# Spreading the last activation-preparation job over more slots of the gate/up loop, and issuing the attention table loads from the GpSimd queue

A Trainium2 kernel in Tile, reviewed for correctness before it was run.

## The reference

~~~python
import math
import jax, jax.numpy as jnp
from jax import lax
import numpy as np
D_MODEL = 2048
BATCH = 1
SEQ = 256
DEPTH = 2
ROPE_THETA = 10000.0
NORM_EPS = 1e-6
RET_HEADS = 8
RET_DK = D_MODEL // 32
RET_DV = D_MODEL // 16
RET_CHUNK = 128
CONV_WIDTH = D_MODEL // 2
CONV_K = 3
DIFF_HEADS = 8
DIFF_HEAD_DIM = D_MODEL // (2 * DIFF_HEADS)
ATTN_BLOCK = 128
FFN_HIDDEN = -(-8 * D_MODEL // (3 * 256)) * 256
RET_QK = RET_HEADS * RET_DK
RET_V = RET_HEADS * RET_DV
HYB_IN = 2 * RET_QK + 2 * RET_V + 3 * CONV_WIDTH
HYB_CAT = RET_V + CONV_WIDTH
DIFF_QKV = 2 * DIFF_HEADS * 2 * DIFF_HEAD_DIM + DIFF_HEADS * 2 * DIFF_HEAD_DIM
DIFF_CAT = DIFF_HEADS * 2 * DIFF_HEAD_DIM
N_EVEN = (DEPTH + 1) // 2
N_ODD = DEPTH // 2
kernel_name = "hybrid_retention_shortconv_diffattn_swiglu"
def _rms(x):
    xf = x.astype(jnp.float32)
    return xf * lax.rsqrt(jnp.mean(xf * xf, axis=-1, keepdims=True) + NORM_EPS)
def rms_norm(x, g):
    return (_rms(x) * g.astype(jnp.float32)).astype(x.dtype)
def rope_tables(seq, dim):
    inv = ROPE_THETA ** (-jnp.arange(0, dim, 2, dtype=jnp.float32) / dim)
    ang = jnp.arange(seq, dtype=jnp.float32)[:, None] * inv[None, :]
    return jnp.cos(ang), jnp.sin(ang)
def apply_rope(x, cos, sin):
    half = x.shape[-1] // 2
    shape = (1, cos.shape[0]) + (1,) * (x.ndim - 3) + (half,)
    c = cos.reshape(shape).astype(x.dtype)
    s = sin.reshape(shape).astype(x.dtype)
    x1, x2 = x[..., :half], x[..., half:]
    return jnp.concatenate([x1 * c - x2 * s, x1 * s + x2 * c], axis=-1)
def retention_chunkwise(q, k, v):
    B, S, H, dk = q.shape
    dv = v.shape[-1]
    C = RET_CHUNK
    n = S // C
    gamma = 1.0 - jnp.exp2(-5.0 - jnp.arange(H, dtype=jnp.float32))
    log_g = jnp.log(gamma)
    idx = jnp.arange(C, dtype=jnp.float32)
    dist = idx[:, None] - idx[None, :]
    decay_in = jnp.where(dist >= 0, jnp.exp(log_g[:, None, None] * jnp.maximum(dist, 0.0)), 0.0)
    q_dec = jnp.exp(log_g[:, None] * (idx + 1.0))[:, :, None]
    k_dec = jnp.exp(log_g[:, None] * (C - 1.0 - idx))[:, :, None]
    chunk_dec = jnp.exp(log_g * C)[:, None, None]
    def to_chunks(t):
        return t.reshape(B, n, C, H, t.shape[-1]).transpose(1, 0, 3, 2, 4)
    def step(state, inp):
        qi, ki, vi = inp
        inner = jnp.einsum('bhid,bhjd->bhij', qi, ki) * decay_in
        o = (jnp.einsum('bhij,bhje->bhie', inner, vi)
             + jnp.einsum('bhid,bhde->bhie', qi * q_dec, state))
        state = chunk_dec * state + jnp.einsum('bhjd,bhje->bhde', ki * k_dec, vi)
        return state, o
    state0 = jnp.zeros((B, H, dk, dv), jnp.float32)
    _, o = lax.scan(step, state0, (to_chunks(q), to_chunks(k), to_chunks(v)))
    return o.transpose(1, 0, 3, 2, 4).reshape(B, S, H, dv)
def causal_depthwise_conv(u, w):
    return lax.conv_general_dilated(
        u, w[:, None, :].astype(u.dtype), window_strides=(1,), padding=[(CONV_K - 1, 0)],
        dimension_numbers=('NWC', 'WIO', 'NWC'), feature_group_count=u.shape[-1])
def hybrid_retention_conv(h, w_in, conv_w, w_out, cos, sin):
    B, S, _ = h.shape
    proj = h @ w_in
    cuts = np.cumsum([RET_QK, RET_QK, RET_V, RET_V, CONV_WIDTH, CONV_WIDTH]).tolist()
    q, k, v, g, cb, cc, cx = jnp.split(proj, cuts, axis=-1)
    q = apply_rope(q.reshape(B, S, RET_HEADS, RET_DK), cos, sin)
    k = apply_rope(k.reshape(B, S, RET_HEADS, RET_DK), cos, sin) * (RET_DK ** -0.5)
    ret = retention_chunkwise(q.astype(jnp.float32), k.astype(jnp.float32),
                              v.reshape(B, S, RET_HEADS, RET_DV).astype(jnp.float32))
    ret = _rms(ret).reshape(B, S, RET_V)
    ret = (jax.nn.silu(g.astype(jnp.float32)) * ret).astype(h.dtype)
    conv_out = cb * causal_depthwise_conv(cc * cx, conv_w)
    return jnp.concatenate([ret, conv_out], axis=-1) @ w_out
def diff_attention(h, w_qkv, q_norm, k_norm, lq1, lk1, lq2, lk2, subln, w_out,
                   lambda_init, cos, sin):
    B, S, _ = h.shape
    H, d = DIFF_HEADS, DIFF_HEAD_DIM
    q, k, v = jnp.split(h @ w_qkv, [2 * H * d, 4 * H * d], axis=-1)
    q = apply_rope(rms_norm(q.reshape(B, S, H, 2, d), q_norm), cos, sin)
    k = apply_rope(rms_norm(k.reshape(B, S, H, 2, d), k_norm), cos, sin)
    v = v.reshape(B, S, H, 2 * d)
    f32 = jnp.float32
    lam = (jnp.exp(jnp.sum(lq1.astype(f32) * lk1.astype(f32)))
           - jnp.exp(jnp.sum(lq2.astype(f32) * lk2.astype(f32))) + lambda_init)
    scale = d ** -0.5
    kpos = jnp.arange(S)
    def block(i):
        start = i * ATTN_BLOCK
        qb = lax.dynamic_slice_in_dim(q, start, ATTN_BLOCK, axis=1)
        s = jnp.einsum('bqhmd,bkhmd->bhmqk', qb, k, preferred_element_type=f32) * scale
        qpos = start + jnp.arange(ATTN_BLOCK)
        s = jnp.where(kpos[None, :] <= qpos[:, None], s, -jnp.inf)
        p = jax.nn.softmax(s, axis=-1)
        w = p[:, :, 0] - lam * p[:, :, 1]
        return jnp.einsum('bhqk,bkhe->bqhe', w.astype(v.dtype), v)
    o = lax.map(block, jnp.arange(S // ATTN_BLOCK))
    o = o.transpose(1, 0, 2, 3, 4).reshape(B, S, H, 2 * d)
    o = rms_norm(o, subln) * (1.0 - lambda_init)
    return o.reshape(B, S, DIFF_CAT) @ w_out
def swiglu(h, w_gate, w_up, w_down):
    return (jax.nn.silu(h @ w_gate) * (h @ w_up)) @ w_down
def setup_inputs(seed: int = 0) -> dict:
    key = jax.random.key(seed)
    ks = jax.random.split(key, 18)
    nrm = jax.random.normal
    f32 = jnp.float32
    def gain(k, shape):
        return 1.0 + 0.02 * nrm(k, shape, f32)
    return {
        "x": nrm(ks[0], (BATCH, SEQ, D_MODEL), f32),
        "norm_mix": gain(ks[1], (DEPTH, D_MODEL)),
        "norm_ffn": gain(ks[2], (DEPTH, D_MODEL)),
        "hyb_w_in": nrm(ks[3], (N_EVEN, D_MODEL, HYB_IN), f32) * D_MODEL ** -0.5,
        "hyb_conv_w": nrm(ks[4], (N_EVEN, CONV_K, CONV_WIDTH), f32) * CONV_K ** -0.5,
        "hyb_w_out": nrm(ks[5], (N_EVEN, HYB_CAT, D_MODEL), f32) * HYB_CAT ** -0.5,
        "diff_w_qkv": nrm(ks[6], (N_ODD, D_MODEL, DIFF_QKV), f32) * D_MODEL ** -0.5,
        "diff_q_norm": gain(ks[7], (N_ODD, DIFF_HEAD_DIM)),
        "diff_k_norm": gain(ks[8], (N_ODD, DIFF_HEAD_DIM)),
        "diff_lambda_q1": 0.1 * nrm(ks[9], (N_ODD, DIFF_HEAD_DIM), f32),
        "diff_lambda_k1": 0.1 * nrm(ks[10], (N_ODD, DIFF_HEAD_DIM), f32),
        "diff_lambda_q2": 0.1 * nrm(ks[11], (N_ODD, DIFF_HEAD_DIM), f32),
        "diff_lambda_k2": 0.1 * nrm(ks[12], (N_ODD, DIFF_HEAD_DIM), f32),
        "diff_subln": gain(ks[13], (N_ODD, 2 * DIFF_HEAD_DIM)),
        "diff_w_out": nrm(ks[14], (N_ODD, DIFF_CAT, D_MODEL), f32) * DIFF_CAT ** -0.5,
        "ffn_w_gate": nrm(ks[15], (DEPTH, D_MODEL, FFN_HIDDEN), f32) * D_MODEL ** -0.5,
        "ffn_w_up": nrm(ks[16], (DEPTH, D_MODEL, FFN_HIDDEN), f32) * D_MODEL ** -0.5,
        "ffn_w_down": nrm(ks[17], (DEPTH, FFN_HIDDEN, D_MODEL), f32) * FFN_HIDDEN ** -0.5,
    }
def reference(x, norm_mix, norm_ffn, hyb_w_in, hyb_conv_w, hyb_w_out,
              diff_w_qkv, diff_q_norm, diff_k_norm, diff_lambda_q1, diff_lambda_k1,
              diff_lambda_q2, diff_lambda_k2, diff_subln, diff_w_out,
              ffn_w_gate, ffn_w_up, ffn_w_down):
    S = x.shape[1]
    cos_r, sin_r = rope_tables(S, RET_DK)
    cos_a, sin_a = rope_tables(S, DIFF_HEAD_DIM)
    for layer in range(DEPTH):
        h = rms_norm(x, norm_mix[layer])
        j = layer // 2
        if layer % 2 == 0:
            x = x + hybrid_retention_conv(h, hyb_w_in[j], hyb_conv_w[j], hyb_w_out[j],
                                          cos_r, sin_r)
        else:
            lambda_init = 0.8 - 0.6 * math.exp(-0.3 * layer)
            x = x + diff_attention(h, diff_w_qkv[j], diff_q_norm[j], diff_k_norm[j],
                                   diff_lambda_q1[j], diff_lambda_k1[j],
                                   diff_lambda_q2[j], diff_lambda_k2[j],
                                   diff_subln[j], diff_w_out[j], lambda_init, cos_a, sin_a)
        x = x + swiglu(rms_norm(x, norm_ffn[layer]), ffn_w_gate[layer], ffn_w_up[layer],
                       ffn_w_down[layer])
    return x
_drawn_inputs = setup_inputs
def setup_inputs(seed=0):
    import zlib
    import numpy as np
    out = dict(_drawn_inputs(seed))
    spreads = {}
    factors = {'norm_ffn': 3.062,
     'diff_q_norm': 5.393,
     'diff_k_norm': 5.447,
     'diff_lambda_q1': 3.565,
     'diff_subln': 26.984,
     'diff_lambda_q2': 2.738}
    for name, (base, spread) in spreads.items():
        noise = np.random.default_rng([zlib.crc32(name.encode()), seed]).standard_normal(out[name].shape)
        drawn = base * np.exp(spread * noise) if base else spread * noise
        out[name] = __import__('jax').numpy.asarray(drawn.astype(out[name].dtype))
    for name, factor in factors.items():
        out[name] = (out[name] * factor).astype(out[name].dtype)
    return out
~~~

## The kernel before

This version passed the check below.

~~~python
import math
from collections import deque
from contextlib import ExitStack
import concourse.bass as bass
import concourse.tile as tile
from concourse import mybir
from concourse._compat import with_exitstack
F32 = mybir.dt.float32
F32R = mybir.dt.float32r
AF = mybir.ActivationFunctionType
ALU = mybir.AluOpType
AX = mybir.AxisListType
PSUM = bass.MemoryType.PSUM
P = 128
D = 2048
S = 256
NT = S // P
KT = D // P
NB = 512
KC = 2
KD = 4
XC = 256
EPS = 1e-6
FFN = 5632
RH, RDK, RDV = 8, 64, 128
CW = 1024
AH, AD = 8, 128
LAMBDA_INIT = 0.8 - 0.6 * math.exp(-0.3)
MASKED = -1e30
@with_exitstack
def decoder_trunk(ctx: ExitStack, tc: tile.TileContext, a: dict):
    nc = tc.nc
    cpool = ctx.enter_context(tc.tile_pool(name="cpool", bufs=1))
    wpool = ctx.enter_context(tc.tile_pool(name="wpool", bufs=4))
    apool = ctx.enter_context(tc.tile_pool(name="apool", bufs=1))
    small = ctx.enter_context(tc.tile_pool(name="small", bufs=3))
    psum = ctx.enter_context(tc.tile_pool(name="psum", bufs=1, space=PSUM))
    class Phase:
        def __init__(self):
            self.pool, self.close, self.raw = None, None, 4
        def begin(self, name, raw):
            if self.close is not None:
                self.close.close()
            self.close = ExitStack()
            self.pool = self.close.enter_context(tc.tile_pool(name=name, bufs=2, reuse_waits="tile"))
            self.raw = raw
        def tile(self, *args, **kw):
            return self.pool.tile(*args, **kw)
        def raw_tile(self, name):
            return self.pool.tile([P, KD, NB], F32, tag="raw", name=name, bufs=self.raw)
    small.tile([P, 96], F32, tag="pad", name="pad_s", bufs=1)
    work = Phase()
    work.begin("mix0", 4)
    ctx.callback(lambda: work.close.close())
    def acc_tile(name):
        return psum.tile([P, NB], F32, tag="mm", name=name, bufs=4)
    def tp_tile(name):
        return psum.tile([P, NB], F32, tag="tp", name=name, bufs=2)
    cpool.tile([P, 96], F32, name="pad_c")
    ident = cpool.tile([P, P], F32, name="ident")
    x_sb = cpool.tile([P, NT, D], F32, name="x_sb")
    gcol = cpool.tile([P, P], F32, name="gcol")
    grow = work.tile([P, 4, P], F32, tag="cc", name="grow")
    mhalf = cpool.tile([P, P], F32, name="mhalf")
    mask = cpool.tile([P, P], F32, name="mask")
    warm = cpool.tile([P, P], F32, name="warm")[:, 0:1]
    nc.gpsimd.memset(mhalf, -0.5)
    nc.scalar.activation(warm, mhalf[:, 0:1], AF.Square)
    def load_x(c):
        cs = slice(c * XC, (c + 1) * XC)
        nc.sync.dma_start(x_sb[:, :, cs], a["x"][0, :, cs].rearrange("(t p) d -> p t d", p=P))
    def tables():
        yield
        nc.sync.dma_start(cosr, a["cosr"].rearrange("(t p) d -> p t d", p=P))
        nc.sync.dma_start(sinr, a["sinr"].rearrange("(t p) d -> p t d", p=P))
        nc.sync.dma_start(decay, a["decay"].rearrange("p (h n) -> p h n", h=RH))
    def load_gains(i, w, n):
        nc.scalar.dma_start(grow[0:n, i], w)
    def turn_gains(i, n):
        pt = tp_tile(f"ptg{i}")
        nc.tensor.transpose(pt[:, :n], grow[:n, i], ident[:n, :n])
        nc.vector.tensor_copy(gcol[:, 32 * i : 32 * i + n], pt[:, :n])
    load_x(0)
    load_gains(0, a["norm_mix"].rearrange("l (k p) -> (l k) p", p=P), 32)
    nc.gpsimd.memset(ident, 0.0)
    nc.gpsimd.affine_select(
        out=ident, in_=ident, compare_op=ALU.not_equal, fill=1.0, base=0,
        pattern=[[-1, P]], channel_multiplier=1,
    )
    turn_gains(0, 32)
    def constants():
        load_gains(1, a["norm_ffn"].rearrange("l (k p) -> (l k) p", p=P), 32)
        load_gains(2, a["hyb_conv_w"][0].rearrange("c (k p) -> (c k) p", p=P), 24)
        yield
        turn_gains(1, 32)
        turn_gains(2, 24)
        nc.gpsimd.memset(mask, 0.0)
        nc.gpsimd.affine_select(
            out=mask, in_=mask, compare_op=ALU.is_ge, fill=MASKED, base=0,
            pattern=[[-1, P]], channel_multiplier=1,
        )
    def rsqrt_mean(out, ss, n):
        w = ss.shape[1]
        nc.vector.tensor_scalar(out, ss, 1.0 / n, EPS, ALU.mult, ALU.add)
        nc.gpsimd.tensor_tensor(out, out, mhalf[:, :w], ALU.pow)
    jobs = deque()
    def step():
        while jobs:
            try:
                next(jobs[0])
                return
            except StopIteration:
                jobs.popleft()
    def flush():
        while jobs:
            step()
    def col_block(name, w, row0, n0, nk, hi, lo, kd=KD):
        acc = [acc_tile(f"{name}_a{t}") for t in range(NT)]
        for c0 in range(0, nk, KC):
            if c0 % KD == 0:
                raw = work.raw_tile(f"{name}_raw{c0}")
            if c0 % kd == 0:
                k0 = row0 + c0 * P
                rows = w[k0 : k0 + kd * P, n0 : n0 + NB].rearrange("(k p) n -> p k n", p=P)
                nc.sync.dma_start(raw[:, c0 % KD : c0 % KD + kd], rows)
            part = raw[:, c0 % KD : c0 % KD + KC]
            whi = wpool.tile([P, KC, NB], F32R, tag="whi", name=f"{name}_hi{c0}")
            nc.scalar.copy(whi, part)
            wlo = wpool.tile([P, KC, NB], F32R, tag="wlo", name=f"{name}_lo{c0}")
            nc.vector.tensor_tensor(wlo, part, whi.bitcast(F32), ALU.subtract)
            for t in range(NT):
                ts = slice(t * P, (t + 1) * P)
                for j in range(KC):
                    k = c0 + j
                    first, last = k == 0, k == nk - 1
                    nc.tensor.matmul(acc[t], lhsT=hi[:, k, ts], rhs=whi[:, j], start=first, stop=False)
                    nc.tensor.matmul(acc[t], lhsT=lo[:, k, ts], rhs=whi[:, j], start=False, stop=False)
                    nc.tensor.matmul(acc[t], lhsT=hi[:, k, ts], rhs=wlo[:, j], start=False, stop=last)
            step()
        flush()
        return acc
    def split_w(src, name):
        whi = wpool.tile([P, KC, NB], F32R, tag="whi", name=name + "_hi")
        nc.scalar.copy(whi, src)
        wlo = wpool.tile([P, KC, NB], F32R, tag="wlo", name=name + "_lo")
        nc.vector.tensor_tensor(wlo, src, whi.bitcast(F32), ALU.subtract)
        return whi, wlo
    AHEAD = 3
    def gate_up(layer, wg, wu, st, r, p0, p1, hi, lo):
        kinds = st.kinds
        nc_ = len(kinds)
        last7 = max(c for c, kind in enumerate(kinds) if kind == 7)
        last8 = max(c for c, kind in enumerate(kinds) if kind == 8)
        chunks = [(b, c) for b in range(p0, p1) for c in range(nc_)]
        tiles, banks, sums, begun = {}, {}, {}, set()
        def load(n):
            if n >= len(chunks):
                return
            b, c = chunks[n]
            nm = f"f{layer}{b}_{c}"
            x, y = work.raw_tile(nm + "x"), work.raw_tile(nm + "y")
            k0 = c * KD * P
            cols = slice(b * NB, (b + 1) * NB)
            def rows(w, nk):
                return w[k0 : k0 + nk * P, cols].rearrange("(k p) n -> p k n", p=P)
            nc.sync.dma_start(y, rows(wu, KD))
            nc.sync.dma_start(x, rows(wg, KD))
            if kinds[c] == 7:
                nc.gpsimd.dma_start(y[:, 0:KC], rows(wg, KC), accum_op=ALU.add)
            tiles[n] = {"w11": x[:, 0:KC], "w21": x[:, KC:KD], "w12": y[:, 0:KC], "w22": y[:, KC:KD]}
        SEVEN = (
            ("w11", (("b1", "a11"),)), ("w21", (("b2", "a12"),)), ("t2", (("b6", "s2"),)), ("t3", (("b7", "s3"),)),
            ("t4", (("b4", "a22"),)), ("t1", (("b5", "s1"),)), ("w22", (("b3", "s4"),)),
        )
        EIGHT = (
            ("w11", (("b2", "a11"), ("b4", "a21"))), ("w21", (("b2", "a12"), ("b4", "a22"))),
            ("w12", (("b5", "a21"), ("b3", "d1"))), ("w22", (("b5", "a22"), ("b3", "d2"))),
        )
        slots = []
        for n, (b, c) in enumerate(chunks):
            for operand, products in SEVEN if kinds[c] == 7 else EIGHT:
                slots.append((n, b, c, operand, products))
        ready = {}
        def prepare(i):
            n, b, c, operand, _ = slots[i]
            w = tiles[n]
            nm = f"f{layer}{b}_{c}"
            where = {"t1": "w12", "t3": "w11", "t4": "w21"}.get(operand, operand)
            ready[i] = split_w(w[where], nm + operand)
            if kinds[c] == 7:
                if operand == "w11":
                    w["t2"] = work.tile([P, KC, NB], F32, tag="t2", name=nm + "t2", bufs=1)
                    nc.vector.tensor_tensor(w["t2"], w["w12"], w["w22"], ALU.add)
                elif operand == "w21":
                    nc.vector.tensor_tensor(w["w11"], w["t2"], w["w11"], ALU.subtract)
                elif operand == "t2":
                    nc.vector.tensor_tensor(w["w21"], w["t2"], w["w21"], ALU.add)
            if operand == "w22":
                load(n + 3)
        def get_banks(b):
            nm = f"f{layer}{b}_"
            for i in (1, 2, 6, 4):
                banks[b, f"b{i}"] = acc_tile(f"{nm}p{i}")
            banks[b, "b7"] = tp_tile(nm + "p7")
            b35 = psum.tile([P, 2, NB], F32, tag="sc", name=nm + "p35")
            banks[b, "b3"], banks[b, "b5"] = b35[:, 0], b35[:, 1]
        def multiply(i):
            n, b, c, operand, products = slots[i]
            whi, wlo = ready.pop(i)
            a = st.blocks(c)
            if (b, "b1") not in banks:
                get_banks(b)
            for bank, act in products:
                ahi, alo = a[act]
                acc = banks[b, bank]
                last = (last7 if bank in ("b1", "b6", "b7") else nc_ - 1) == c
                last = last and (kinds[c] == 7 or operand in ("w21", "w22"))
                for j in range(KC):
                    first = (b, bank) not in begun
                    begun.add((b, bank))
                    nc.tensor.matmul(acc, lhsT=ahi[:, j], rhs=whi[:, j], start=first, stop=False)
                    nc.tensor.matmul(acc, lhsT=alo[:, j], rhs=whi[:, j], start=False, stop=False)
                    nc.tensor.matmul(acc, lhsT=ahi[:, j], rhs=wlo[:, j], start=False, stop=last and j == KC - 1)
        later = {}
        def gather(i):
            n, b, c, operand, _ = slots[i]
            nm = f"f{layer}{b}"
            def at(k, f):
                later.setdefault(i + k, []).append(f)
            if c == last7 and operand == "t3":
                u = work.tile([P, NT, NB], F32, tag="u", name=nm + "u", bufs=1)
                g = work.tile([P, NT, NB], F32, tag="gs", name=nm + "gs", bufs=1)
                sums[b] = u, g
                def copies():
                    nc.scalar.copy(u[:, 0], banks[b, "b1"])
                    nc.scalar.copy(g[:, 0], banks[b, "b1"])
                def inner():
                    nc.vector.tensor_tensor(u[:, 0], banks[b, "b6"], u[:, 0], ALU.subtract)
                    nc.vector.tensor_tensor(u[:, 1], banks[b, "b7"], u[:, 0], ALU.add)
                at(2, copies)
                at(4, inner)
            if c == nc_ - 1 and operand == "w21":
                u, g = sums[b]
                def gates():
                    nc.vector.tensor_tensor(g[:, 0], banks[b, "b2"], g[:, 0], ALU.add)
                    nc.vector.tensor_tensor(g[:, 1], banks[b, "b4"], u[:, 1], ALU.subtract)
                def silu():
                    for t in range(NT):
                        nc.scalar.activation(g[:, t], g[:, t], AF.Silu, scale=r[:, t : t + 1])
                at(0, gates)
                at(6, silu)
            if c == nc_ - 1 and operand == "w22":
                u, g = sums[b]
                def ups():
                    nc.vector.tensor_tensor(u[:, 1], banks[b, "b5"], u[:, 1], ALU.add)
                    nc.vector.tensor_tensor(u[:, 0], banks[b, "b5"], u[:, 0], ALU.add)
                    nc.vector.tensor_tensor(u[:, 0], banks[b, "b3"], u[:, 0], ALU.add)
                def hidden():
                    for t in range(NT):
                        nc.vector.scalar_tensor_tensor(
                            g[:, t], u[:, t], r[:, t : t + 1], g[:, t], op0=ALU.mult, op1=ALU.mult
                        )
                    jobs.append(splits((g[:, 0], g[:, 1]), hi, lo, 4 * (b - p0), f"h{layer}{b}"))
                at(1, ups)
                at(8, hidden)
        with tc.manual_schedule():
            for n in range(3):
                load(n)
            for i in range(AHEAD):
                prepare(i)
            for i, (n, b, c, operand, _) in enumerate(slots):
                if i + AHEAD < len(slots):
                    prepare(i + AHEAD)
                multiply(i)
                gather(i)
                for f in later.pop(i, ()):
                    f()
                if kinds[c] == 8 and n % nc_ == 1 and operand != "w11":
                    step()
            for i in sorted(later):
                for f in later[i]:
                    f()
    def act_pair(nk, tag, name):
        hi = apool.tile([P, nk, S], F32R, tag=tag + "h", name=name + "_hi")
        lo = apool.tile([P, nk, S], F32R, tag=tag + "l", name=name + "_lo")
        return hi, lo
    def split4(src, hi, lo, k0, t, name):
        pt = tp_tile(f"{name}_tp")
        for j in range(4):
            nc.tensor.transpose(pt[:, j * P : (j + 1) * P], src[:, j * P : (j + 1) * P], ident)
        pv = pt.rearrange("p (j s) -> p j s", j=4)
        ts = slice(t * P, (t + 1) * P)
        nc.scalar.copy(hi[:, k0 : k0 + 4, ts], pv)
        nc.vector.tensor_tensor(lo[:, k0 : k0 + 4, ts], pv, hi.bitcast(F32)[:, k0 : k0 + 4, ts], ALU.subtract)
    class Stream:
        def __init__(self, name, g0, kinds=None):
            self.name, self.g0, self.kinds = name, g0, kinds
            self.sums = {}
            self.hi, self.lo = act_pair(KT, "xT", name)
            self.ss = small.tile([P, NT, 4], F32, tag="ss", name=name + "_ss")
            self.r = small.tile([P, NT], F32, tag="r", name=name + "_r")
        def squares(self, c):
            cs = slice(c * NB, (c + 1) * NB)
            for t in range(NT):
                junk = work.tile([P, NB], F32, tag="junk", name=f"{self.name}_j{c}{t}")
                nc.scalar.activation(junk, x_sb[:, t, cs], AF.Square, accum_out=self.ss[:, t, c : c + 1])
        def pair(self, q):
            pt = tp_tile(f"{self.name}_tp{q}")
            for j in range(2):
                k = 2 * q + j
                for t in range(NT):
                    nc.tensor.transpose(
                        pt[:, j * S + t * P : j * S + (t + 1) * P], x_sb[:, t, k * P : (k + 1) * P], ident
                    )
            for j in range(2):
                k = 2 * q + j
                g = gcol[:, self.g0 + k : self.g0 + k + 1]
                pv = pt[:, j * S : (j + 1) * S]
                nc.scalar.activation(self.hi[:, k], pv, AF.Copy, scale=g)
                nc.vector.scalar_tensor_tensor(
                    self.lo[:, k], pv, g, self.hi.bitcast(F32)[:, k], op0=ALU.mult, op1=ALU.subtract
                )
        def quad(self, c):
            nm = f"{self.name}_c{c}"
            xg = work.tile([P, KD, S], F32, tag="u", name=nm + "xg", bufs=1)
            for q in range(2):
                pt = tp_tile(f"{nm}_tp{q}")
                for j in range(2):
                    k = KD * c + 2 * q + j
                    for t in range(NT):
                        nc.tensor.transpose(
                            pt[:, j * S + t * P : j * S + (t + 1) * P], x_sb[:, t, k * P : (k + 1) * P], ident
                        )
                for j in range(2):
                    k = KD * c + 2 * q + j
                    g = gcol[:, self.g0 + k : self.g0 + k + 1]
                    nc.scalar.activation(xg[:, 2 * q + j], pt[:, j * S : (j + 1) * S], AF.Copy, scale=g)
            ks = slice(KD * c, KD * c + KD)
            nc.scalar.copy(self.hi[:, ks], xg)
            nc.vector.tensor_tensor(self.lo[:, ks], xg, self.hi.bitcast(F32)[:, ks], ALU.subtract)
            k1, k2, t0, t1 = slice(0, KC), slice(KC, KD), slice(0, P), slice(P, S)
            n = 4 if self.kinds[c] == 7 else 2
            d = work.tile([P, n, KC, P], F32, tag="gs", name=nm + "sum", bufs=1)
            if n == 4:
                nc.vector.tensor_tensor(d[:, 0], xg[:, k1, t1], xg[:, k2, t1], ALU.subtract)
                nc.vector.tensor_tensor(d[:, 2], xg[:, k1, t1], xg[:, k1, t0], ALU.subtract)
                nc.vector.tensor_tensor(d[:, 1], xg[:, k2, t1], d[:, 2], ALU.subtract)
                nc.vector.tensor_tensor(d[:, 3], xg[:, k2, t0], d[:, 1], ALU.subtract)
            else:
                nc.vector.tensor_tensor(
                    d.rearrange("p i k s -> p (i k) s"), xg[:, :, t0], xg[:, :, t1], ALU.subtract
                )
            hi = work.tile([P, n, KC, P], F32R, tag=f"sh{c}", name=nm + "_sh", bufs=1)
            lo = work.tile([P, n, KC, P], F32R, tag=f"sl{c}", name=nm + "_sl", bufs=1)
            nc.scalar.copy(hi, d)
            nc.vector.tensor_tensor(lo, d, hi.bitcast(F32), ALU.subtract)
            self.sums[c] = hi, lo
        def blocks(self, c):
            out = {}
            for t in range(NT):
                for h in range(2):
                    ks, ts = slice(KD * c + KC * h, KD * c + KC * (h + 1)), slice(t * P, (t + 1) * P)
                    out[f"a{t + 1}{h + 1}"] = self.hi[:, ks, ts], self.lo[:, ks, ts]
            hi, lo = self.sums[c]
            for i, nm in enumerate(("s1", "s2", "s3", "s4") if self.kinds[c] == 7 else ("d1", "d2")):
                out[nm] = hi[:, i], lo[:, i]
            return out
        def scale(self):
            s1 = small.tile([P, NT], F32, tag="s1", name=self.name + "_s1")
            nc.vector.reduce_sum(s1, self.ss, axis=AX.X)
            rsqrt_mean(self.r, s1, D)
        def part(self, c):
            yield
            if self.kinds:
                self.quad(c)
            else:
                self.pair(2 * c)
                self.pair(2 * c + 1)
            yield
            self.squares(c)
            if c == 3:
                self.scale()
        def whole(self):
            for q in range(1, KT // 2):
                load_x(q)
                self.pair(q)
                yield
            for c in range(4):
                self.squares(c)
            self.scale()
    def add_residual(acc, c):
        cs = slice(c * NB, (c + 1) * NB)
        for t in range(NT):
            nc.vector.tensor_tensor(x_sb[:, t, cs], acc[t], x_sb[:, t, cs], ALU.add)
    def rope(psum_in, r, cos, sin, out, h, hd, name):
        half = hd // 2
        v = psum_in.rearrange("p (h d) -> p h d", d=hd)
        ca = work.tile([P, h, hd], F32, tag="ropeA", name=name + "_A")
        cb = work.tile([P, h, hd], F32, tag="ropeB", name=name + "_B")
        nc.vector.scalar_tensor_tensor(
            ca, v, r, cos.unsqueeze(1).to_broadcast([P, h, hd]), op0=ALU.mult, op1=ALU.mult
        )
        for i in range(2):
            o, s = slice(i * half, (i + 1) * half), slice((1 - i) * half, (2 - i) * half)
            nc.vector.scalar_tensor_tensor(
                cb[:, :, o], v[:, :, s], r, sin[:, o].unsqueeze(1).to_broadcast([P, h, half]),
                op0=ALU.mult, op1=ALU.mult,
            )
        nc.gpsimd.tensor_tensor(out.rearrange("p (h d) -> p h d", d=hd), ca, cb, ALU.add)
    def transpose4(src, dst, t, name):
        pt = tp_tile(f"{name}_tp")
        for j in range(4):
            nc.tensor.transpose(pt[:, j * P : (j + 1) * P], src[:, j * P : (j + 1) * P], ident)
        nc.scalar.copy(dst[:, :, t * P : (t + 1) * P], pt.rearrange("p (j s) -> p j s", j=4))
    def transposes(srcs, dst, name, wait=1):
        for _ in range(wait):
            yield
        for t in range(NT):
            yield
            transpose4(srcs[t], dst, t, f"{name}{t}")
    def splits(srcs, hi, lo, k0, name):
        for t in range(NT):
            yield
            split4(srcs[t], hi, lo, k0, t, f"{name}{t}")
    st = Stream("n0", 0)
    st.pair(0)
    jobs.append(st.whole())
    jobs.append(constants())
    jobs.append(tables())
    r0 = st.r
    cosr = cpool.tile([P, NT, RDK], F32, name="cosr")
    sinr = cpool.tile([P, NT, RDK], F32, name="sinr")
    w_in = a["hyb_w_in"][0]
    ca_hi, ca_lo = act_pair(KT, "act", "cat")
    decay = work.tile([P, RH, S], F32, tag="mix", name="decay", bufs=1)
    def proj(name, n0, kd=KD):
        return col_block(name, w_in, 0, n0, KT, st.hi, st.lo, kd)
    qT = work.tile([P, 4, S], F32, tag="aTq", name="rqT", bufs=1)
    kT = work.tile([P, 4, S], F32, tag="aTk", name="rkT", bufs=1)
    for nm, n0, dst in (("rq", 0, qT), ("rk", 512, kT)):
        acc = proj(nm, n0, KC if n0 == 0 else KD)
        rots = []
        for t in range(NT):
            rot = work.tile([P, NB], F32, tag="rot", name=f"{nm}_rot{t}")
            rope(acc[t], r0[:, t : t + 1], cosr[:, t], sinr[:, t], rot, RH, RDK, f"{nm}{t}")
            rots.append(rot)
        jobs.append(transposes(rots, dst, nm))
    def retention(half, vv, rets):
        po = [tp_tile(f"ro{half}{t}") for t in range(NT)]
        for pr in range(2):
            pair = 2 * half + pr
            yield
            sc = psum.tile([P, 2, NB], F32, tag="sc", name=f"rsc{pair}")
            for hh in range(2):
                hs = slice(hh * RDK, (hh + 1) * RDK)
                nc.tensor.matmul(sc[:, hh, 0:S], lhsT=kT[hs, pair, 0:P], rhs=qT[hs, pair, :], start=True, stop=True)
                nc.tensor.matmul(sc[:, hh, S : S + P], lhsT=kT[hs, pair, P:S], rhs=qT[hs, pair, P:S], start=True, stop=True)
            sd = work.tile([P, 2, 384], F32, tag="pw", name=f"rsd{pair}")
            dp = decay[:, 2 * pair : 2 * pair + 2]
            nc.vector.tensor_tensor(sd[:, :, 0:S], sc[:, :, 0:S], dp, ALU.mult)
            nc.vector.tensor_tensor(sd[:, :, S:384], sc[:, :, S:384], dp[:, :, 0:P], ALU.mult)
            yield
            for hh in range(2):
                vs = slice((2 * pr + hh) * RDV, (2 * pr + hh + 1) * RDV)
                nc.tensor.matmul(po[0][:, vs], lhsT=sd[:, hh, 0:P], rhs=vv[:, 0, vs], start=True, stop=True)
                nc.tensor.matmul(po[1][:, vs], lhsT=sd[:, hh, P:S], rhs=vv[:, 0, vs], start=True, stop=False)
                nc.tensor.matmul(po[1][:, vs], lhsT=sd[:, hh, S : S + P], rhs=vv[:, 1, vs], start=False, stop=True)
        for t in range(NT):
            sq = work.tile([P, NB], F32, tag="junk", name=f"rsq{half}{t}")
            nc.scalar.activation(sq, po[t], AF.Square)
            s4 = small.tile([P, 4], F32, tag="s4", name=f"rs4{half}{t}")
            nc.vector.reduce_sum(s4, sq.rearrange("p (h d) -> p h d", h=4), axis=AX.X)
            rr = small.tile([P, 4], F32, tag="r4", name=f"rr{half}{t}")
            rsqrt_mean(rr, s4, RDV)
            nc.vector.tensor_tensor(
                rets[t].rearrange("p (h d) -> p h d", h=4), po[t].rearrange("p (h d) -> p h d", h=4),
                rr.unsqueeze(2).to_broadcast([P, 4, RDV]), ALU.mult,
            )
    for half in range(2):
        acc = proj(f"rv{half}", 1024 + half * NB)
        vv = work.tile([P, NT, NB], F32, tag="rv", name=f"rv_sb{half}", bufs=1)
        for t in range(NT):
            nc.scalar.activation(vv[:, t], acc[t], AF.Copy, scale=r0[:, t : t + 1])
        rets = [work.tile([P, NB], F32, tag="on", name=f"ret{half}{t}") for t in range(NT)]
        jobs.append(retention(half, vv, rets))
        acc = proj(f"rg{half}", 2048 + half * NB)
        gs = work.tile([P, NT, NB], F32, tag="gs", name=f"rgs{half}", bufs=1)
        for t in range(NT):
            nc.scalar.activation(gs[:, t], acc[t], AF.Silu, scale=r0[:, t : t + 1])
            nc.gpsimd.tensor_tensor(rets[t], rets[t], gs[:, t], ALU.mult)
        jobs.append(splits(rets, ca_hi, ca_lo, 4 * half, f"ret{half}"))
    uy = work.tile([P, 4, 2 * S + 32], F32, tag="mix", name="uy", bufs=1)[:, :, 0 : 2 * S + 2]
    uT, y = uy[:, :, 0 : S + 2], uy[:, :, S + 2 :]
    nc.gpsimd.memset(uT[:, :, 0:2], 0.0)
    def conv_in(half, u):
        for t in range(NT):
            yield
            pt = tp_tile(f"uT{half}{t}")
            for j in range(4):
                nc.tensor.transpose(pt[:, j * P : (j + 1) * P], u[t][:, j * P : (j + 1) * P], ident)
            nc.scalar.copy(uT[:, :, 2 + t * P : 2 + (t + 1) * P], pt.rearrange("p (j s) -> p j s", j=4))
        for j in range(4):
            w = [gcol[:, 64 + 8 * i + 4 * half + j : 65 + 8 * i + 4 * half + j] for i in range(3)]
            nc.vector.tensor_scalar(y[:, j], uT[:, j, 0:S], w[0], None, ALU.mult)
            for i in (1, 2):
                nc.vector.scalar_tensor_tensor(y[:, j], uT[:, j, i : i + S], w[i], y[:, j], op0=ALU.mult, op1=ALU.add)
    def conv_out(half, cb):
        for q in range(2):
            yield
            pt = tp_tile(f"cbT{half}{q}")
            for j in range(2):
                k = 2 * q + j
                for t in range(NT):
                    nc.tensor.transpose(
                        pt[:, j * S + t * P : j * S + (t + 1) * P], cb[t][:, k * P : (k + 1) * P], ident
                    )
            ks = slice(2 * q, 2 * q + 2)
            kd = slice(8 + 4 * half + 2 * q, 8 + 4 * half + 2 * q + 2)
            nc.vector.tensor_tensor(y[:, ks], pt.rearrange("p (j s) -> p j s", j=2), y[:, ks], ALU.mult)
            nc.scalar.copy(ca_hi[:, kd], y[:, ks])
            nc.vector.tensor_tensor(ca_lo[:, kd], y[:, ks], ca_hi.bitcast(F32)[:, kd], ALU.subtract)
    for half in range(2):
        acc = proj(f"cc{half}", 4096 + half * NB)
        cc = [work.tile([P, NB], F32, tag="cc", name=f"cc_sb{half}{t}") for t in range(NT)]
        for t in range(NT):
            nc.scalar.activation(cc[t], acc[t], AF.Copy, scale=r0[:, t : t + 1])
        acc = proj(f"cx{half}", 5120 + half * NB)
        for t in range(NT):
            nc.vector.scalar_tensor_tensor(cc[t], acc[t], r0[:, t : t + 1], cc[t], op0=ALU.mult, op1=ALU.mult)
        jobs.append(conv_in(half, cc))
        acc = proj(f"cb{half}", 3072 + half * NB)
        cb = [work.tile([P, NB], F32, tag="cc", name=f"cb_sb{half}{t}") for t in range(NT)]
        for t in range(NT):
            nc.scalar.activation(cb[t], acc[t], AF.Copy, scale=r0[:, t : t + 1])
        jobs.append(conv_out(half, cb))
    def out_proj(name, w, nk, hi, lo, g0, row0=0, stream=True, kinds=None, begin=None):
        nxt = Stream(name, g0, kinds) if stream else None
        for c in range(4):
            acc = col_block(f"{name}o{c}", w, row0, c * NB, nk, hi, lo)
            add_residual(acc, c)
            if begin and c == 1:
                work.begin(*begin)
                jobs.append(nxt.part(0))
            if nxt and (begin is None or c > 0):
                jobs.append(nxt.part(c))
        return (nxt, nxt.r) if nxt else None
    def ffn(layer, st, r, after):
        wg, wu, wd = a["ffn_w_gate"][layer], a["ffn_w_up"][layer], a["ffn_w_down"][layer]
        res = None
        for part, (p0, p1) in enumerate(((0, 4), (4, 8), (8, 11))):
            hi, lo = act_pair(KT, "act", f"h{layer}{part}")
            gate_up(layer, wg, wu, st, r, p0, p1, hi, lo)
            nk, row0 = 4 * (p1 - p0), p0 * NB
            if part < 2:
                out_proj(f"d{layer}{part}", wd, nk, hi, lo, 0, row0, stream=False)
            elif after is not None:
                res = out_proj(f"d{layer}b", wd, nk, hi, lo, after, row0)
            else:
                for c in range(4):
                    acc = col_block(f"d{layer}b{c}", wd, row0, c * NB, nk, hi, lo)
                    add_residual(acc, c)
                    for t in range(NT):
                        nc.scalar.dma_start(
                            a["out"][0, t * P : (t + 1) * P, c * NB : (c + 1) * NB],
                            x_sb[:, t, c * NB : (c + 1) * NB],
                        )
        return res
    KINDS = (7, 8, 7, 8)
    st, r = out_proj("n1", a["hyb_w_out"][0], KT, ca_hi, ca_lo, 32, kinds=KINDS, begin=("ffn0", 6))
    st, r = ffn(0, st, r, 16)
    work.begin("mix1", 4)
    cosa = work.tile([P, NT, AD], F32, tag="ropeA", name="cosa")
    sina = work.tile([P, NT, AD], F32, tag="ropeB", name="sina")
    nc.scalar.dma_start(cosa, a["cosa"].rearrange("(t p) d -> p t d", p=P))
    nc.scalar.dma_start(sina, a["sina"].rearrange("(t p) d -> p t d", p=P))
    gains = work.tile([P, 6, AD], F32, tag="pw", name="gains")
    for i, nm in enumerate(
        ("diff_q_norm", "diff_k_norm", "diff_lambda_q1", "diff_lambda_k1", "diff_lambda_q2", "diff_lambda_k2")
    ):
        nc.scalar.dma_start(gains[:, i], a[nm].to_broadcast([P, AD]))
    rtab = work.tile([P, 5, NT, AD], F32, tag="mix", name="rtab", bufs=1)
    subln = rtab[:, 4].rearrange("p t d -> p (t d)")
    nc.scalar.dma_start(subln, a["diff_subln"].to_broadcast([P, 2 * AD]))
    lam2 = small.tile([P, 2], F32, tag="lam2", name="lam2")
    lp = work.tile([P, 2, AD], F32, tag="rot", name="lp")
    for i in range(2):
        nc.vector.tensor_tensor(lp[:, i], gains[:, 2 + 2 * i], gains[:, 3 + 2 * i], ALU.mult)
    nc.vector.reduce_sum(lam2, lp, axis=AX.X)
    nc.scalar.activation(lam2, lam2, AF.Exp)
    nlam = cpool.tile([P, P], F32, name="nlam")[:, 0:1]
    nc.vector.tensor_tensor(nlam, lam2[:, 1:2], lam2[:, 0:1], ALU.subtract)
    nc.vector.tensor_scalar(nlam, nlam, -LAMBDA_INIT, None, ALU.add)
    tabs = []
    hd = AD // 2
    for i in range(2):
        ct, sn = rtab[:, 2 * i], rtab[:, 2 * i + 1]
        g = gains[:, i]
        nc.gpsimd.tensor_tensor(ct, cosa, g.unsqueeze(1).to_broadcast([P, NT, AD]), ALU.mult)
        for o, s in ((slice(0, hd), slice(hd, AD)), (slice(hd, AD), slice(0, hd))):
            nc.gpsimd.tensor_tensor(
                sn[:, :, o], sina[:, :, o], g[:, s].unsqueeze(1).to_broadcast([P, NT, hd]), ALU.mult
            )
        tabs.append((ct, sn))
    w_qkv = a["diff_w_qkv"][0]
    o_hi, o_lo = act_pair(KT, "act", "oT")
    scale = AD ** -0.5
    def rotary(i, nm, acc, grp):
        ct, sn = tabs[i]
        rots = []
        for t in range(NT):
            sb = work.tile([P, NB], F32, tag="cc", name=f"a{nm}sb{grp}{t}")
            nc.scalar.activation(sb, acc[t], AF.Copy, scale=r[:, t : t + 1])
            sq = work.tile([P, NB], F32, tag="junk", name=f"a{nm}sq{grp}{t}")
            nc.gpsimd.tensor_tensor(sq, sb, sb, ALU.mult)
            s4 = small.tile([P, 4], F32, tag="s4", name=f"a{nm}s4{grp}{t}")
            nc.vector.reduce_sum(s4, sq.rearrange("p (h d) -> p h d", h=4), axis=AX.X)
            rr = small.tile([P, 4], F32, tag="r4", name=f"a{nm}rr{grp}{t}")
            rsqrt_mean(rr, s4, AD)
            v = sb.rearrange("p (h d) -> p h d", d=AD)
            nc.vector.tensor_tensor(v, v, rr.unsqueeze(2).to_broadcast([P, 4, AD]), ALU.mult)
            ra = work.tile([P, 4, AD], F32, tag="ropeA", name=f"a{nm}A{grp}{t}")
            rb = work.tile([P, 4, AD], F32, tag="ropeB", name=f"a{nm}B{grp}{t}")
            nc.vector.tensor_tensor(ra, v, ct[:, t].unsqueeze(1).to_broadcast([P, 4, AD]), ALU.mult)
            for o, s in ((slice(0, hd), slice(hd, AD)), (slice(hd, AD), slice(0, hd))):
                nc.gpsimd.tensor_tensor(
                    rb[:, :, o], v[:, :, s], sn[:, t, o].unsqueeze(1).to_broadcast([P, 4, hd]), ALU.mult
                )
            rot = work.tile([P, NB], F32, tag="rot", name=f"a{nm}rot{grp}{t}")
            nc.vector.tensor_tensor(rot.rearrange("p (h d) -> p h d", d=AD), ra, rb, ALU.add)
            rots.append(rot)
        return rots
    def softmax(grp, hh, aq, ak):
        nm = f"{grp}{hh}"
        sc = psum.tile([P, 2, NB], F32, tag="sc", name=f"asc{nm}")
        for m in range(2):
            i = 2 * hh + m
            nc.tensor.matmul(sc[:, m, 0:P], lhsT=aq[:, i, 0:P], rhs=ak[:, i, 0:P], start=True, stop=True)
            nc.tensor.matmul(sc[:, m, P : P + S], lhsT=aq[:, i, P:S], rhs=ak[:, i, :], start=True, stop=True)
        for c in (0, 2 * P):
            cs = slice(c, c + P)
            nc.vector.tensor_tensor(
                sc[:, :, cs], sc[:, :, cs], mask.unsqueeze(1).to_broadcast([P, 2, P]), ALU.add
            )
        mx = small.tile([P, 2, 2], F32, tag="mx", name=f"mx{nm}")
        nc.vector.reduce_max(mx[:, 0], sc[:, :, 0:P], axis=AX.X)
        nc.vector.reduce_max(mx[:, 1], sc[:, :, P : P + S], axis=AX.X)
        nm_ = small.tile([P, 2, 2], F32, tag="nm", name=f"nm{nm}")
        nc.vector.tensor_scalar(nm_, mx, -scale, None, ALU.mult)
        p = work.tile([P, 2, 384], F32, tag="pw", name=f"p{nm}")
        sm = small.tile([P, 2, 2], F32, tag="sm", name=f"sm{nm}")
        for m in range(2):
            for t, cs in ((0, slice(0, P)), (1, slice(P, 384))):
                nc.scalar.activation(
                    p[:, m, cs], sc[:, m, cs], AF.Exp, bias=nm_[:, t, m : m + 1], scale=scale,
                    accum_out=sm[:, t, m : m + 1],
                )
        rs = small.tile([P, 2, 2], F32, tag="rs", name=f"rs{nm}")
        nc.vector.reciprocal(rs, sm)
        nc.vector.tensor_scalar(rs[:, :, 1], rs[:, :, 1], nlam, None, ALU.mult)
        for t, cs in ((0, slice(0, P)), (1, slice(P, 384))):
            nc.vector.tensor_scalar(p[:, 1, cs], p[:, 1, cs], rs[:, t, 1:2], None, ALU.mult)
            nc.vector.scalar_tensor_tensor(
                p[:, 0, cs], p[:, 0, cs], rs[:, t, 0:1], p[:, 1, cs], op0=ALU.mult, op1=ALU.add
            )
        return p
    def weights(grp, aq, ak, wts):
        ps = []
        for hh in range(2):
            yield
            ps.append(softmax(grp, hh, aq, ak))
        for hh in range(2):
            yield
            pt = tp_tile(f"wT{grp}{hh}")
            for j in range(3):
                nc.tensor.transpose(pt[:, j * P : (j + 1) * P], ps[hh][:, 0, j * P : (j + 1) * P], ident)
            whi = work.tile([P, 384], F32R, tag="wth", name=f"wth{grp}{hh}")
            nc.scalar.copy(whi, pt[:, 0:384])
            wlo = work.tile([P, 384], F32R, tag="wtl", name=f"wtl{grp}{hh}")
            nc.vector.tensor_tensor(wlo, pt[:, 0:384], whi.bitcast(F32), ALU.subtract)
            wts.append((whi, wlo))
    def attend(grp, wts, vhi, vlo):
        on = [work.tile([P, NB], F32, tag="on", name=f"on{grp}{t}") for t in range(NT)]
        for hh in range(2):
            yield
            nm = f"{grp}{hh}"
            vs = slice(hh * S, (hh + 1) * S)
            whi, wlo = wts[hh]
            po = tp_tile(f"ao{nm}")
            for i, (t, kt) in enumerate(((0, 0), (1, 0), (1, 1))):
                o, ws = po[:, t * S : (t + 1) * S], slice(i * P, (i + 1) * P)
                nc.tensor.matmul(o, lhsT=whi[:, ws], rhs=vhi[:, kt, vs], start=kt == 0, stop=False)
                nc.tensor.matmul(o, lhsT=wlo[:, ws], rhs=vhi[:, kt, vs], start=False, stop=False)
                nc.tensor.matmul(o, lhsT=whi[:, ws], rhs=vlo[:, kt, vs], start=False, stop=kt == t)
            so = small.tile([P, NT], F32, tag="so", name=f"so{nm}")
            sq = work.tile([P, NB], F32, tag="junk", name=f"osq{nm}")
            nc.scalar.activation(sq, po, AF.Square)
            nc.vector.reduce_sum(so, sq.rearrange("p (t d) -> p t d", t=2), axis=AX.X)
            ro = small.tile([P, NT], F32, tag="ro", name=f"ro{nm}")
            rsqrt_mean(ro, so, 2 * AD)
            nc.vector.tensor_scalar(ro, ro, 1.0 - LAMBDA_INIT, None, ALU.mult)
            for t in range(NT):
                nc.vector.scalar_tensor_tensor(
                    on[t][:, vs], po[:, t * S : (t + 1) * S], ro[:, t : t + 1], subln, op0=ALU.mult, op1=ALU.mult
                )
        yield
        yield from splits(on, o_hi, o_lo, 4 * grp, f"on{grp}")
    for grp in range(4):
        qk = []
        for i, nm in enumerate("qk"):
            acc = col_block(f"a{nm}{grp}", w_qkv, 0, i * 2048 + grp * NB, KT, st.hi, st.lo)
            dst = work.tile([P, 4, S], F32, tag="aT" + nm, name=f"aT{nm}{grp}", bufs=1)
            jobs.append(transposes(rotary(i, nm, acc, grp), dst, f"a{nm}{grp}", 2))
            qk.append(dst)
        wts = []
        jobs.append(weights(grp, *qk, wts))
        acc = col_block(f"av{grp}", w_qkv, 0, 4096 + grp * NB, KT, st.hi, st.lo)
        vhi = work.tile([P, NT, NB], F32R, tag="rv", name=f"av_hi{grp}", bufs=1)
        vlo = work.tile([P, NT, NB], F32R, tag="gs", name=f"av_lo{grp}", bufs=1)
        for t in range(NT):
            nc.scalar.activation(vhi[:, t], acc[t], AF.Copy, scale=r[:, t : t + 1])
            nc.vector.scalar_tensor_tensor(
                vlo[:, t], acc[t], r[:, t : t + 1], vhi.bitcast(F32)[:, t], op0=ALU.mult, op1=ALU.subtract
            )
        jobs.append(attend(grp, wts, vhi, vlo))
    st, r = out_proj("n3", a["diff_w_out"][0], KT, o_hi, o_lo, 48, kinds=KINDS, begin=("ffn1", 6))
    ffn(1, st, r, None)
_INS = [
    "x", "norm_mix", "norm_ffn", "hyb_w_in", "hyb_conv_w", "hyb_w_out", "diff_w_qkv", "diff_q_norm",
    "diff_k_norm", "diff_lambda_q1", "diff_lambda_k1", "diff_lambda_q2", "diff_lambda_k2", "diff_subln",
    "diff_w_out", "ffn_w_gate", "ffn_w_up", "ffn_w_down",
]
def _tables():
    import numpy as np
    f32 = np.float32
    out = {}
    for nm, dim in (("r", RDK), ("a", AD)):
        inv = (f32(10000.0) ** (-np.arange(0, dim, 2, dtype=f32) / f32(dim))).astype(f32)
        ang = (np.arange(S, dtype=f32)[:, None] * inv[None, :]).astype(f32).astype(np.float64)
        c, s = np.cos(ang), np.sin(ang)
        out["cos" + nm] = np.concatenate([c, c], 1).astype(f32)
        out["sin" + nm] = np.concatenate([-s, s], 1).astype(f32)
    gamma = f32(1.0) - np.exp2(f32(-5.0) - np.arange(RH, dtype=f32)).astype(f32)
    log_g = np.log(gamma.astype(np.float64)).astype(f32).astype(np.float64)
    dist = np.arange(S)[None, :] - np.arange(P)[:, None]
    dec = np.where(dist >= 0, np.exp(log_g[:, None, None] * np.maximum(dist, 0)), 0.0) * RDK ** -0.5
    dec = dec.transpose(1, 0, 2)
    out["decay"] = np.ascontiguousarray(dec.reshape(P, RH * S)).astype(f32)
    return out
def kernel(**inputs):
    import numpy as _np
    import concourse.bacc as _bacc
    import concourse.tile as _tile
    from concourse import mybir as _mybir
    from concourse.bass_utils import run_bass_kernel_spmd as _run
    nc = _bacc.Bacc("TRN2", target_bir_lowering=False, num_devices=1)
    given = {name: _np.ascontiguousarray(inputs[name]) for name in _INS}
    given.update(_tables())
    arrays, aps = {}, {}
    for name, arr in given.items():
        arrays[f"in_{name}_dram"] = arr
        aps[name] = nc.dram_tensor(
            f"in_{name}_dram", arr.shape, _mybir.dt.from_np(arr.dtype), kind="ExternalInput"
        ).ap()
    aps["out"] = nc.dram_tensor("out_0_dram", (1, S, D), F32, kind="ExternalOutput").ap()
    with _tile.TileContext(nc, schedule_with_timeline_sim=True) as tc:
        decoder_trunk(tc, aps)
    r = _run(nc, [arrays], core_ids=[0])
    return r.results[0]["out_0_dram"]
~~~

## The change

The gate/up phase runs a pending job that transposes and splits the last quarter of the normalised activations. The change cuts that job into smaller pieces by making `quad` a generator with pauses for chunk 3, and gives the loop seven job slots per block across chunks 1 and 2 instead of three in chunk 1. Matmuls are then held up less by one large burst of transposes, copies and subtractions. The rotary, gain and subln loads of the attention layer move from the ScalarE queue to the GpSimd queue, so that ScalarE does not stall on them.

~~~diff
--- before.py
+++ after.py
@@ -274,9 +274,9 @@
                 multiply(i)
                 gather(i)
                 for f in later.pop(i, ()):
                     f()
-                if kinds[c] == 8 and n % nc_ == 1 and operand != "w11":
+                if (c == 1 and operand != "w11") or (c == 2 and operand in ("w11", "w21", "t2", "t3")):
                     step()
             for i in sorted(later):
                 for f in later[i]:
                     f()
@@ -334,13 +334,17 @@
                 for j in range(2):
                     k = KD * c + 2 * q + j
                     g = gcol[:, self.g0 + k : self.g0 + k + 1]
                     nc.scalar.activation(xg[:, 2 * q + j], pt[:, j * S : (j + 1) * S], AF.Copy, scale=g)
+                if c == 3:
+                    yield
             ks = slice(KD * c, KD * c + KD)
             nc.scalar.copy(self.hi[:, ks], xg)
             nc.vector.tensor_tensor(self.lo[:, ks], xg, self.hi.bitcast(F32)[:, ks], ALU.subtract)
             k1, k2, t0, t1 = slice(0, KC), slice(KC, KD), slice(0, P), slice(P, S)
             n = 4 if self.kinds[c] == 7 else 2
+            if c == 3:
+                yield
             d = work.tile([P, n, KC, P], F32, tag="gs", name=nm + "sum", bufs=1)
             if n == 4:
                 nc.vector.tensor_tensor(d[:, 0], xg[:, k1, t1], xg[:, k2, t1], ALU.subtract)
                 nc.vector.tensor_tensor(d[:, 2], xg[:, k1, t1], xg[:, k1, t0], ALU.subtract)
@@ -371,9 +375,9 @@
             rsqrt_mean(self.r, s1, D)
         def part(self, c):
             yield
             if self.kinds:
-                self.quad(c)
+                yield from self.quad(c)
             else:
                 self.pair(2 * c)
                 self.pair(2 * c + 1)
             yield
@@ -570,18 +574,18 @@
     st, r = ffn(0, st, r, 16)
     work.begin("mix1", 4)
     cosa = work.tile([P, NT, AD], F32, tag="ropeA", name="cosa")
     sina = work.tile([P, NT, AD], F32, tag="ropeB", name="sina")
-    nc.scalar.dma_start(cosa, a["cosa"].rearrange("(t p) d -> p t d", p=P))
-    nc.scalar.dma_start(sina, a["sina"].rearrange("(t p) d -> p t d", p=P))
+    nc.gpsimd.dma_start(cosa, a["cosa"].rearrange("(t p) d -> p t d", p=P))
+    nc.gpsimd.dma_start(sina, a["sina"].rearrange("(t p) d -> p t d", p=P))
     gains = work.tile([P, 6, AD], F32, tag="pw", name="gains")
     for i, nm in enumerate(
         ("diff_q_norm", "diff_k_norm", "diff_lambda_q1", "diff_lambda_k1", "diff_lambda_q2", "diff_lambda_k2")
     ):
-        nc.scalar.dma_start(gains[:, i], a[nm].to_broadcast([P, AD]))
+        nc.gpsimd.dma_start(gains[:, i], a[nm].to_broadcast([P, AD]))
     rtab = work.tile([P, 5, NT, AD], F32, tag="mix", name="rtab", bufs=1)
     subln = rtab[:, 4].rearrange("p t d -> p (t d)")
-    nc.scalar.dma_start(subln, a["diff_subln"].to_broadcast([P, 2 * AD]))
+    nc.gpsimd.dma_start(subln, a["diff_subln"].to_broadcast([P, 2 * AD]))
     lam2 = small.tile([P, 2], F32, tag="lam2", name="lam2")
     lp = work.tile([P, 2, AD], F32, tag="rot", name="lp")
     for i in range(2):
         nc.vector.tensor_tensor(lp[:, i], gains[:, 2 + 2 * i], gains[:, 3 + 2 * i], ALU.mult)
~~~

## The check

The check is the build for the chip, then a run in the instruction-level simulator with its race detector on. The run must end, and the outputs must be finite and agree with the reference within bounds. The ways it can end:

A. it passes
B. a data race: two accesses to the same memory (SBUF, PSUM or DRAM) that nothing orders, a PSUM bank conflict among them
C. a semaphore race: a wait that different increments can meet, or an increment or clear that is not ordered with a wait and can change what the wait sees
D. deadlock or hang: instructions wait on each other for ever, whether the build finds the cycle, the simulator stops, or the run times out
E. NaN or inf turns up in an output or on the way
F. wrong values: finite, but they differ from the reference by more than the check allows
G. a read of memory that was never written or still holds another tile's data, or an access out of bounds
H. the build refuses the kernel: no space, an operand or instruction that the hardware rules do not allow, or a check of the builder such as low-precision accumulation
I. the chip stops the program with an error

## The review, before the run

**Order of the pending job against its consumers.** On entry to the first gate/up block, `jobs` holds only `part(3)`, because every `col_block` ends in `flush()` and `part(3)` is appended after the last one. The new slots resume it as follows.
- c=1 `w21`: runs to the first `yield` of `part`.
- c=1 `w12`: q=0 transposes and scaled copies.
- c=1 `w22`: q=1.
- c=2 `w11`: `hi`/`lo` for k 12..15.
- c=2 `w21`: `d`, `sh3`/`sl3`, `self.sums[3]`.
- c=2 `t2`: `squares(3)`, `scale()`, and the job ends.
- c=2 `t3`: the deque is empty and `step()` returns.

Six resumptions are needed and seven are offered. The first reader of `sums[3]` and of `hi[:, 12:16]` is `st.blocks(3)` in `multiply` at c=3 `w11`, which comes later. `prepare` runs three slots ahead but touches only weights. The first reader of `r` is `silu`, six slots after c=3 `w21`, in the next block. All of these follow their writers.

**Generator plumbing.** `quad` has one caller, now `yield from self.quad(c)`. For c in 0..2 no `yield` is reached, so it runs whole in one resumption, as before. The first two pauses are inside the `q` loop, and its locals survive them.

**Tag `u`, one slot.** `xg` now lives from c=1 `w12` to c=2 `w21`. The next `u` tile is requested at c=2 `t3` and first written by `copies` two slots later. Nothing else takes `u` between the pauses.

**Tag `gs`, one slot.** `d` is both written and last read at c=2 `w21`. `g` is first written by `copies` at c=2 `t1`. This ordering is the tightest place: with two more pauses, `d` would come after the request for `g` and `sums[3]` would draw close to its use. As written, the last use of both shared tags is two slots before `t3`.

**PSUM.** Four `mm` banks, two `tp` banks and two `sc` banks make eight. `b7` holds one `tp` slot from c=0 `t3` to `inner` at c=3 `w11`. The two `pt` tiles of `quad(3)` share the other: the first is fully read by its activations before the second is written. The old version ran both under the same condition. The transposes use a bank that no open accumulation group owns, so no first-matmul clear can hurt a partial sum.

**Later blocks.** `hidden` falls eight slots after c=3 `w22`. Chunk 0 has seven slots, so that is c=1 `w11` of the next block. `splits` needs three resumptions and gets them at c=1 `w21`, `w12` and `w22`, exactly as before. `g` is read out before the next `g` is written, and the c=2 steps find nothing. The last block's split is still drained by the following `col_block`.

**Deadlock under `manual_schedule`.** In emission order, no tile's first write needs a slot whose last reader comes later.

**DMA change.** Nine loads move to GpSimd with the same shapes, dtypes and destinations. The Trainium skill's "DMA: Bandwidth & Descriptors" page ties only transpose to the hardware queues; plain copies and a repeated source are fine from GpSimd. The largest are [128, 2, 128] loads with 512-byte runs, a modest descriptor count. Some of their consumers, such as `nc.gpsimd.tensor_tensor(ct, cosa, ...)`, share the issuing engine, but Tile tracks the DMA as its own processor and waits on its semaphore. Reuse of the closed `ffn0` memory goes through tile releases. Those include the accumulating loads into `raw`, whose readers have already waited.

**Numerics.** The arithmetic is unchanged; only issue time and issuing queue differ. No tile changes size, so space is unchanged.

**Least trusted place.** The one-slot `gs`/`u` handover, then the longer waits on the Pool queue at the pool switch. Both close.

Chances: A 92%, B 1%, C 1%, D 3%, E 0.5%, F 0.5%, G 1%, H 1%, I 0%.

Forecast: A

## The result

The version passed the check. It also gave the right result on a Trainium2 chip.

## Which parts matter

Each of these was run through the same check:

- the change without its part at lines 574 to 575 (from `nc.scalar.dma_start(cosa, a["cosa"].rearrange("(t p) d -> p t d", p=P)`) of the kernel before: passed the check
- the change without its part at lines 580 to 583 (from `nc.scalar.dma_start(gains[:, i], a[nm].to_broadcast([P, AD]))`) of the kernel before: passed the check

## Why

The change passed the check and gave the right result on the chip. Two things can break in it: the order of the split-up job, and the queue of nine loads.

**The job finishes before its readers.** On entry to the first gate/up block only `part(3)` is pending, since each `col_block` ends in `flush()`. With `if c == 3: yield` inside the `q` loop and again before `d`, it needs six resumptions: the first `yield`, `q` = 0, `q` = 1, `hi`/`lo`, `d` with `self.sums[c] = hi, lo`, then `squares` and `scale`. The new condition offers seven: `w21`, `w12`, `w22` of chunk 1 and `w11`, `w21`, `t2`, `t3` of chunk 2. So `sums[3]` is set at chunk 2 `w21` and `r` at chunk 2 `t2`.

The readers come later. `st.blocks(c)` first asks for chunk 3 at chunk 3 `w11`. `silu` reads `r` six slots after chunk 3 `w21`, which is `t3` of chunk 0 in the next block.

**The small slips (all not run).**
- Keeping `self.quad(c)` without `yield from` would build a generator that never runs, for every chunk, because the function now contains a `yield`. `self.sums[c]` would then miss its key while the program is traced.
- Keeping the old condition, with three slots, would stop the job after `q` = 1. `sums[3]` would be missing at chunk 3.
- Two more pauses ahead of `scale()` would make eight resumptions. The last piece would wait for chunk 1 of the next block, and `silu` would be emitted before anything wrote `r`.

**Shared one-slot tags.** `xg` (tag `u`) and `d` (tag `gs`) are last read at chunk 2 `w21`. The next tiles of those tags are first written by `copies`, at `at(2, copies)` after `t3`, which is `t1` of chunk 2. Tile gives a slot at the first write, so the old readers come first in code order.

**PSUM.** `b7` keeps one `tp` slot from its first write at chunk 0 `t3` until `inner` at chunk 3 `w11`. Both `pt` tiles of `quad(3)` use the other slot in turn, the second waiting for the scaled copies of the first. The earlier version, which passed, did the same under the same held bank. The transposes do not share a bank with an open sum.

**Later blocks.** `hidden` falls at chunk 1 `w11`, because chunk 0 fills seven of its eight slots. `splits` needs three resumptions and gets the three of chunk 1, as before. `g` is last read there, before the next `copies`.

**The loads.** Shapes, dtypes and destinations are as before; only the issuing queue differs. The transfers are plain float32 copies, some from a broadcast source. Tile orders each with its consumers and with the release of the closed pool's memory. Leaving out the `cosa`/`sina` move still passed, and so did leaving out the `gains`/`subln` move. Neither move therefore needs the other.

**Not settled.** No run left out the pauses, the `yield from` or the new slot condition, so their coupling rests on counting in the code. Nothing printed shows whether the change made the kernel faster.

## On a chip

The result states that the output was also right on a Trainium2 chip, so correctness there rests on that run, and timing is not shown for either place. By the Trainium skill's "SBUF — State Buffer" page, descriptors for DMAs issued from GpSimd are written by its cores and can be held up while VectorE runs in a 2-port mode, so the moved loads may be delayed in a way this check does not judge.

## The review in hindsight

The forecast was right. The step that decided it was the count, "Six resumptions are needed and seven are offered", set against the first readers of `sums[3]` and `r`. The check of `hidden` at chunk 1 `w11` closed the later blocks in the same way.

One flaw is real. The review called the `gs` handover the tightest place: "with two more pauses, `d` would come after the request for `g`". That holds only if both pauses stand before `d`. Even then the request is harmless, because a slot is given at the first write and `copies` writes `g` two slots after `t3`.

The tighter limit follows from the review's own numbers. With one spare resumption, an eighth would push `scale()` into chunk 1 of the next block, behind `silu`, which reads `r` at chunk 0 `t3`. The least-trusted place should have been the supply of job slots against the reader of `r`. This did not affect the forecast.

## What to carry to other kernels

When a job is cut into more pieces with `yield`, count its resumptions against the slots that the loop offers, and place every output of the job before its first reader in code order. Check the last output too, since it is the one that slips first when the slots run out. When a function becomes a generator, check that each caller now drives it. When plain loads move to the GpSimd queue, check that none of them is a plain DMA transpose, which the Trainium skill's "DMA: Bandwidth & Descriptors" page ties to the hardware queues.
